# Fourier mixing stage rewritten to use the half-spectrum symmetry of real input, with sum and difference passes on the vector and scalar engines

A Trainium2 kernel in raw Bass, reviewed for correctness before it was run.

## The reference

~~~python
import jax, jax.numpy as jnp
from jax import lax
import numpy as np
D_MODEL = 2048
BATCH = 1
SEQ = 256
DEPTH = 2
CTX_LEN = 256
GRID_W = 64
HEAD_DIM = 128
N_HEADS = (D_MODEL // 2) // HEAD_DIM
N_KV_HEADS = N_HEADS // 4
GQA_GROUP = N_HEADS // N_KV_HEADS
Q_WIDTH = N_HEADS * HEAD_DIM
KV_WIDTH = N_KV_HEADS * HEAD_DIM
N_FOURIER_GROUPS = 4
FOURIER_WIDTH = D_MODEL // 2
FOURIER_GROUP_DIM = FOURIER_WIDTH // N_FOURIER_GROUPS
EVEN_IN_WIDTH = FOURIER_WIDTH + Q_WIDTH + 2 * KV_WIDTH
EVEN_MIX_WIDTH = FOURIER_WIDTH + Q_WIDTH
WINDOW = 128
BLOCK = 128
ATTN_SCALE = HEAD_DIM ** -0.5
ROPE_THETA = 10000.0
ROPE_AXIS_DIM = HEAD_DIM // 2
CONV_WIDTH = 3
CONV_DIM = D_MODEL
D_FF = 4 * D_MODEL
N_MOD = 6
NORM_EPS = 1e-6
NEG_INF = -1e30
kernel_name = "hybrid_fourier_swa_shortconv_dit"
def rmsnorm(t, gain):
    tf = t.astype(jnp.float32)
    tf = tf * lax.rsqrt(jnp.mean(tf * tf, axis=-1, keepdims=True) + NORM_EPS)
    return tf.astype(t.dtype) * gain
def modulate(t, gain, shift, scale):
    return rmsnorm(t, gain) * (1 + scale) + shift
def axial_rope_tables(n_tok):
    rows = n_tok // GRID_W
    row = jnp.repeat(jnp.arange(rows, dtype=jnp.float32), GRID_W)
    col = jnp.tile(jnp.arange(GRID_W, dtype=jnp.float32), rows)
    inv_freq = ROPE_THETA ** (-jnp.arange(0, ROPE_AXIS_DIM, 2, dtype=jnp.float32) / ROPE_AXIS_DIM)
    ang = jnp.stack([row[:, None] * inv_freq, col[:, None] * inv_freq], axis=1)
    return jnp.cos(ang), jnp.sin(ang)
def apply_axial_rope(t, cos, sin):
    b, n, h, _ = t.shape
    tf = t.astype(jnp.float32).reshape(b, n, h, 2, 2, ROPE_AXIS_DIM // 2)
    t1, t2 = tf[..., 0, :], tf[..., 1, :]
    cs, sn = cos[None, :, None], sin[None, :, None]
    out = jnp.stack([t1 * cs - t2 * sn, t2 * cs + t1 * sn], axis=-2)
    return out.reshape(b, n, h, HEAD_DIM).astype(t.dtype)
def to_heads(t, n_heads):
    return t.reshape(t.shape[0], t.shape[1], n_heads, HEAD_DIM)
def fourier_mix(u):
    b, n, _ = u.shape
    ug = u.astype(jnp.float32).reshape(b, n, N_FOURIER_GROUPS, FOURIER_GROUP_DIM)
    y = jnp.fft.fft2(ug, axes=(1, 3)).real * (n * FOURIER_GROUP_DIM) ** -0.5
    return y.reshape(b, n, FOURIER_WIDTH).astype(u.dtype)
def sink_logits(sink):
    return sink.astype(jnp.float32).reshape(N_KV_HEADS, GQA_GROUP, 1, 1)
def sink_softmax(scores, sink_l):
    m = sink_l
    for s in scores:
        m = jnp.maximum(m, s.max(axis=-1, keepdims=True))
    exps = [jnp.exp(s - m) for s in scores]
    den = jnp.exp(sink_l - m)
    for e in exps:
        den = den + e.sum(axis=-1, keepdims=True)
    return [e / den for e in exps]
def band_blocks(t):
    b, n = t.shape[:2]
    tb = t.reshape(b, n // BLOCK, BLOCK, N_KV_HEADS, HEAD_DIM)
    tp = jnp.pad(tb, ((0, 0), (1, 1), (0, 0), (0, 0), (0, 0)))
    return jnp.concatenate([tp[:, :-2], tp[:, 1:-1], tp[:, 2:]], axis=2)
def window_attention(q, k, v, k_ctx, v_ctx, sink):
    b, n = q.shape[:2]
    nb = n // BLOCK
    qb = q.reshape(b, nb, BLOCK, N_KV_HEADS, GQA_GROUP, HEAD_DIM)
    kb, vb = band_blocks(k), band_blocks(v)
    s_loc = jnp.einsum('bnqkgd,bnskd->bnkgqs', qb, kb, preferred_element_type=jnp.float32) * ATTN_SCALE
    s_ctx = jnp.einsum('bnqkgd,bckd->bnkgqc', qb, k_ctx, preferred_element_type=jnp.float32) * ATTN_SCALE
    qi = jnp.arange(BLOCK)[:, None]
    kj = jnp.arange(3 * BLOCK)[None, :]
    kpos = (jnp.arange(nb)[:, None, None] - 1) * BLOCK + kj
    valid = (jnp.abs(kj - BLOCK - qi) <= WINDOW) & (kpos >= 0) & (kpos < n)
    s_loc = jnp.where(valid[None, :, None, None], s_loc, NEG_INF)
    p_loc, p_ctx = sink_softmax([s_loc, s_ctx], sink_logits(sink))
    o = (jnp.einsum('bnkgqs,bnskd->bnqkgd', p_loc.astype(v.dtype), vb)
         + jnp.einsum('bnkgqc,bckd->bnqkgd', p_ctx.astype(v.dtype), v_ctx))
    return o.reshape(b, n, Q_WIDTH)
def context_attention(q_c, k_c, v_c, sink):
    b, m = q_c.shape[:2]
    qg = q_c.reshape(b, m, N_KV_HEADS, GQA_GROUP, HEAD_DIM)
    s = jnp.einsum('bqkgd,bckd->bkgqc', qg, k_c, preferred_element_type=jnp.float32) * ATTN_SCALE
    (p,) = sink_softmax([s], sink_logits(sink))
    o = jnp.einsum('bkgqc,bckd->bqkgd', p.astype(v_c.dtype), v_c)
    return o.reshape(b, m, Q_WIDTH)
def split_even(p):
    return jnp.split(p, [FOURIER_WIDTH, FOURIER_WIDTH + Q_WIDTH, FOURIER_WIDTH + Q_WIDTH + KV_WIDTH], axis=-1)
def short_conv_mix(u, w_in, conv_w, w_out):
    gb, gc, xv = jnp.split(u @ w_in, 3, axis=-1)
    z = gc * xv
    zp = jnp.pad(z, ((0, 0), (1, 1), (0, 0)))
    y = conv_w[0] * zp[:, :-2] + conv_w[1] * zp[:, 1:-1] + conv_w[2] * zp[:, 2:]
    return (gb * y) @ w_out
def sq_relu_mlp(u, w1, w2):
    return jnp.square(jax.nn.relu(u @ w1)) @ w2
def setup_inputs(seed: int = 0) -> dict:
    key = jax.random.key(seed)
    ks = jax.random.split(key, 16)
    n_att = (DEPTH + 1) // 2
    n_conv = DEPTH // 2
    def nrm(k, shape, fan_in):
        return jax.random.normal(k, shape, jnp.float32) * fan_in ** -0.5
    return {
        "x": jax.random.normal(ks[0], (BATCH, SEQ, D_MODEL), jnp.float32),
        "c": jax.random.normal(ks[1], (BATCH, D_MODEL), jnp.float32),
        "ctx": jax.random.normal(ks[2], (BATCH, CTX_LEN, D_MODEL), jnp.float32),
        "c_ctx": jax.random.normal(ks[3], (D_MODEL,), jnp.float32),
        "w_mod": nrm(ks[4], (DEPTH, D_MODEL, N_MOD * D_MODEL), D_MODEL),
        "b_mod": 0.01 * jax.random.normal(ks[5], (DEPTH, N_MOD * D_MODEL), jnp.float32),
        "norm_gains": 1.0 + 0.01 * jax.random.normal(ks[6], (DEPTH, 4, D_MODEL), jnp.float32),
        "att_w_in": nrm(ks[7], (n_att, D_MODEL, EVEN_IN_WIDTH), D_MODEL),
        "att_sink": jax.random.normal(ks[8], (n_att, N_HEADS), jnp.float32),
        "att_w_out": nrm(ks[9], (n_att, EVEN_MIX_WIDTH, D_MODEL), EVEN_MIX_WIDTH),
        "conv_w_in": nrm(ks[10], (n_conv, D_MODEL, 3 * CONV_DIM), D_MODEL),
        "conv_w": nrm(ks[11], (n_conv, CONV_WIDTH, CONV_DIM), CONV_WIDTH),
        "conv_w_out": nrm(ks[12], (n_conv, CONV_DIM, D_MODEL), CONV_DIM),
        "mlp_w1": nrm(ks[13], (DEPTH, D_MODEL, D_FF), D_MODEL),
        "mlp_w2": nrm(ks[14], (DEPTH, D_FF, D_MODEL), D_FF),
    }
def reference(x, c, ctx, c_ctx, w_mod, b_mod, norm_gains, att_w_in, att_sink, att_w_out,
              conv_w_in, conv_w, conv_w_out, mlp_w1, mlp_w2):
    n_tok = x.shape[1]
    cos, sin = axial_rope_tables(n_tok)
    silu_c = jax.nn.silu(c)
    silu_cc = jax.nn.silu(c_ctx)
    h_ctx = ctx
    for l in range(DEPTH):
        g = norm_gains[l]
        is_attn = l % 2 == 0
        ctx_update = any(j % 2 == 0 for j in range(l + 1, DEPTH))
        sh_m, sc_m, gt_m, sh_f, sc_f, gt_f = [t[:, None] for t in
                                              jnp.split(silu_c @ w_mod[l] + b_mod[l], N_MOD, axis=-1)]
        if is_attn or ctx_update:
            csh_m, csc_m, cgt_m, csh_f, csc_f, cgt_f = jnp.split(silu_cc @ w_mod[l] + b_mod[l], N_MOD, axis=-1)
        ux = modulate(x, g[0], sh_m, sc_m)
        if is_attn:
            a = l // 2
            w_in, w_out, sink = att_w_in[a], att_w_out[a], att_sink[a]
            uc = modulate(h_ctx, g[0], csh_m, csc_m)
            if ctx_update:
                f_c, q_c, k_c, v_c = split_even(uc @ w_in)
            else:
                k_c, v_c = jnp.split(uc @ w_in[:, FOURIER_WIDTH + Q_WIDTH:], 2, axis=-1)
            k_c, v_c = to_heads(k_c, N_KV_HEADS), to_heads(v_c, N_KV_HEADS)
            f_x, q_x, k_x, v_x = split_even(ux @ w_in)
            q_x = apply_axial_rope(to_heads(q_x, N_HEADS), cos, sin)
            k_x = apply_axial_rope(to_heads(k_x, N_KV_HEADS), cos, sin)
            v_x = to_heads(v_x, N_KV_HEADS)
            attn_x = window_attention(q_x, k_x, v_x, k_c, v_c, sink)
            mix_x = jnp.concatenate([fourier_mix(f_x), attn_x], axis=-1) @ w_out
            if ctx_update:
                attn_c = context_attention(to_heads(q_c, N_HEADS), k_c, v_c, sink)
                mix_c = jnp.concatenate([fourier_mix(f_c), attn_c], axis=-1) @ w_out
        else:
            m = l // 2
            mix_x = short_conv_mix(ux, conv_w_in[m], conv_w[m], conv_w_out[m])
            if ctx_update:
                mix_c = short_conv_mix(modulate(h_ctx, g[0], csh_m, csc_m), conv_w_in[m], conv_w[m], conv_w_out[m])
        x = x + gt_m * rmsnorm(mix_x, g[1])
        x = x + gt_f * rmsnorm(sq_relu_mlp(modulate(x, g[2], sh_f, sc_f), mlp_w1[l], mlp_w2[l]), g[3])
        if ctx_update:
            h_ctx = h_ctx + cgt_m * rmsnorm(mix_c, g[1])
            h_ctx = h_ctx + cgt_f * rmsnorm(sq_relu_mlp(modulate(h_ctx, g[2], csh_f, csc_f), mlp_w1[l], mlp_w2[l]), g[3])
    return x
_drawn_inputs = setup_inputs
def setup_inputs(seed=0):
    import zlib
    import numpy as np
    out = dict(_drawn_inputs(seed))
    spreads = {}
    factors = {'b_mod': 2.704, 'norm_gains': 3.884, 'att_sink': 8.0}
    for name, (base, spread) in spreads.items():
        noise = np.random.default_rng([zlib.crc32(name.encode()), seed]).standard_normal(out[name].shape)
        drawn = base * np.exp(spread * noise) if base else spread * noise
        out[name] = __import__('jax').numpy.asarray(drawn.astype(out[name].dtype))
    for name, factor in factors.items():
        out[name] = (out[name] * factor).astype(out[name].dtype)
    return out
~~~

## The kernel before

This version passed the check below.

Parts that the change does not touch are left out, as marked.

~~~python
from contextlib import ExitStack
import concourse.bass as bass
from concourse import mybir
F32 = mybir.dt.float32
F32R = mybir.dt.float32r
ALU = mybir.AluOpType
ACT = mybir.ActivationFunctionType
AX_X = mybir.AxisListType.X
RADD = bass.bass_isa.ReduceOp.add
P = 128
D = 2048
T = 256
KC = D // P
GW = 512
SLOTS = 4
CPS = 2
SL = KC // CPS
HEADS, KV_HEADS, HD = 8, 2, 128
GQA = HEADS // KV_HEADS
FG = 4
D_FF = 4 * D
SCALE = float(HD) ** -0.5
EPS_COL, SEL_COL, TAB_FIRST, TAB_W = 256, 258, 260, 2052
HALF = D // 2
UNIT = KC
START_SLABS = 4 * KC
START_F = 3 * KC
EARLY = 8
START_SLOTS = SLOTS + EARLY
PG_Q, PG_KV, PG_F, PG_WO = 0, 2, 3, 5
ATT_COLS = (1024, 1536, 2048, 0, 512)
PG_MLP = (9, 57)
PG_CONV, PG_CO = 41, 53
W_KV, W_F = 2 * SL, 3 * SL
def slab_of(pg):
    return SL * pg
UNITS = [(0, 4, 0), (0, 4, 1), (0, 3, 0), (0, 2, 0), (0, 2, 1), (0, 3, 1), (0, 5, 0),
         (1, 0, 0), (1, 0, 1), (1, 1, 0), (1, 1, 1), (1, 2, 0), (0, 5, 1), (1, 2, 1),
         (1, 4, 0), (1, 4, 1), (1, 3, 0), (1, 3, 1), (1, 5, 0), (1, 5, 1)]
MIX_UNITS = (2, 3)
LATE_UNIT, LATE_SLOTS = 4, 3
ACT_PAIRS = (1, 3, 5)
DVE_FIRST = 2
POOL_FIRST = 5
COLUMN_UNITS = (5, 17)
GATES = (3, 4, 6, 11, 12, 13, 18, 19)
U_WO, U_MLP0, U_CO, U_MLP1 = 5, 6, 17, 18
PAIRS = KC // 2
UNIT_AT = ((0,), (1,), (), (), (), (2,), (3,), ())
UNIT_EARLY = ((0, ((0,), (1,), (), (2,), (), (3,), (4,), ())), (5, ((0,), (1,), (), (2,), (), (3,), (4,), ())),
# ... lines 51 to 71 left out
def backbone_program(nc, x_in, c_in, ctx_in, c_ctx, w_mod, b_mod, gains, att_w_in, sink, att_w_out,
                     conv_w_in, conv_w, conv_w_out, mlp_w1, mlp_w2, tables, out):
    with ExitStack() as ctx:
        def sb(name, shape, dt=F32):
            return ctx.enter_context(nc.sbuf_tensor(name, shape, dt))
        def sem(name):
            return ctx.enter_context(nc.semaphore(name))
        x = sb("x", [P, 2, D])
        u = sb("u", [P, KC, 2 * T], F32R)
        with nc.sbuf_tensor("early", [P, EARLY, 1024], F32) as early:
# ... lines 82 to 107 left out
        ps = ctx.enter_context(nc.psum_tensor("ps", [P, 8, 512], F32))
# ... lines 109 to 122 left out
        fin = yf[:, 2048:4096].rearrange("p (a n) -> p a n", a=2)
        qh = fq[:, 0:8, :]
        prob = [yf[:, 512 * i:512 * i + 512] for i in range(2)]
        probT = [ff[:, 2048 + 1024 * i:3072 + 1024 * i].rearrange("p (k q) -> p k q", k=4) for i in range(2)]
        row = (red[:, :], acc[:, 1, :])
        mix_row = (red[:, :], ff[:, 0:HALF])
        late_sum = early[:, LATE_SLOTS, :]
        first_row = diag[:, 2, :]
        yt = yf.rearrange("p (a d) -> p a d", a=2)
        ucs = (tuple(yf[:, 1024 + GW * m:1024 + GW * (m + 1)] for m in range(2)),
               tuple(tmp[m][:, :, :].rearrange("p c t -> p (c t)") for m in range(2)))
        whole = [tmp[a][:, :, :].rearrange("p c t -> p (c t)") for a in range(2)]
        gate = (kv[:, :], ff[:, 0:D], kv[:, :], ff[:, 0:D])
        bias_row = tab[:, 1028:2052]
        sqj = [ff[:, 2048 + GW * i:2048 + GW * (i + 1)] for i in range(4)]
        mt = [fq[:, 8 + 2 * i:10 + 2 * i, :] for i in range(2)]
        yy, zz, xz = (st[:, 8 * i:8 * i + 8] for i in range(3))
        yy2, zz2, xz2 = (st[:, 24 + 2 * i:26 + 2 * i] for i in range(3))
        sd_y, r_y, sd_x, r_x, n_x, part, n_c, sd_c, r_c = (st[:, 30 + 2 * i:32 + 2 * i] for i in range(9))
        tsum = [fq[:, 8 + 2 * i:10 + 2 * i, :] for i in range(2)]
        relu2 = [fq[:, 12 + 2 * i:14 + 2 * i, :] for i in range(2)]
        cgc = fq[:, 0:4, :]
        zpad = ff[:, 1024:1024 + 4 * (T + 2)].rearrange("p (m t) -> p m t", m=4)
        cy = ff[:, 2056:3080].rearrange("p (m t) -> p m t", m=4)
        tab_landed, small_landed, x_landed, ctx_landed = (sem(n) for n in (
            "tab_landed", "small_landed", "x_landed", "ctx_landed"))
        w_landed = [sem(f"w_landed{i}") for i in range(SLOTS)]
        start_landed = [sem(f"start_landed{i}") for i in range(START_SLOTS)]
        m_landed = [sem(f"m_landed{i}") for i in range(2)]
        mix_landed = [sem(f"mix_landed{i}") for i in range(SLOTS)]
        late_landed = [sem(f"late_landed{i}") for i in range(LATE_SLOTS)]
# ... lines 154 to 167 left out
            "sq_ready", "sd_ready", "rstd_ready", "diag_ready", "u_t"))
        ysq_ready, yg_ready, zsq_ready, xz_ready, sums_ready, n_step, x_step = (sem(n) for n in (
            "ysq_ready", "yg_ready", "zsq_ready", "xz_ready", "sums_ready", "n_step", "x_step"))
        first_scaled, x_scaled, act_shifted = sem("first_scaled"), sem("x_scaled"), sem("act_shifted")
        rows_landed, gs_ready, u_shifted, u_hi, u_ready, n_sums = (sem(n) for n in (
            "rows_landed", "gs_ready", "u_shifted", "u_hi", "u_ready", "n_sums"))
        c_shifted, c_hi, c_ready = (sem(n) for n in ("c_shifted", "c_hi", "c_ready"))
        rope_swapped, rope_step, rope_done = (sem(n) for n in ("rope_swapped", "rope_step", "rope_done"))
        v_ready = sem("v_ready")
        s_done, masked, max_ready, negm_ready, p_ready, den_ready, rden_ready, pn_ready = (sem(n) for n in (
            "s_done", "masked", "max_ready", "negm_ready", "p_ready", "den_ready", "rden_ready", "pn_ready"))
        pt_done, pt_copied, pv_done, o_hi, o_ready = (sem(n) for n in (
            "pt_done", "pt_copied", "pv_done", "o_hi", "o_ready"))
        fa_done, fa_copied, fb_done, fb_hi, f_ready = (sem(n) for n in (
            "fa_done", "fa_copied", "fb_done", "fb_hi", "f_ready"))
        relu2_ready, h_hi, h_ready = (sem(n) for n in ("relu2_ready", "h_hi", "h_ready"))
        z_edges, z_ready, conv_step = (sem(n) for n in ("z_edges", "z_ready", "conv_step"))
        cv_ready, v_hi, conv_ready = sem("cv_ready"), sem("v_hi"), sem("conv_ready")
        out_stored = sem("out_stored")
        def start_slot(w):
            return w % START_SLOTS if w < START_F else SLOTS + (w - START_F) % EARLY
        def start_slab(w):
            i = start_slot(w)
            return raw[:, i, :] if i < SLOTS else early[:, i - SLOTS, :]
        def start_rounds(w):
            return w // START_SLOTS + 1 if w < START_F else START_F // START_SLOTS + (w - START_F) // EARLY + 1
        def modc_col(what, which):
            return modc[:, what, :].rearrange("p (c w) -> p c w", w=2)[:, :, which:which + 1]
        def left(slot, half):
            return ps[:, 4 * slot + 2 * half:4 * slot + 2 * half + 2, 0:T]
        def right(slot, half):
            return ps[:, 4 * slot + 2 * half:4 * slot + 2 * half + 2, T:2 * T]
        def two_tiles(bank):
            return ps[:, bank, :].rearrange("p (c t) -> p c t", c=2)
        def row_of(pg, a):
# ... lines 203 to 209 left out
        def _(sp):
            def rows(t):
                return t.rearrange("(c p) -> c p", p=P)
            stage = acc[:, 0, :]
            sp.dma_start(tab[:, 0:TAB_FIRST], tables[:, 0:TAB_FIRST]).then_inc(tab_landed, 16)
            sp.dma_start(stage[0:16, 0:128], rows(c_in.rearrange("a d -> (a d)"))).then_inc(small_landed, 16)
            sp.dma_start(stage[16:32, 0:128], rows(c_ctx)).then_inc(small_landed, 16)
# ... lines 217 to 269 left out
            def load_rows(j, half):
# ... lines 271 to 275 left out
                sp.dma_start(bias_row,
                             b_mod[l, col:col + HALF].unsqueeze(0).broadcast_to([P, HALF])).then_inc(rows_landed, 16)
            def gate_rows(un):
                sp.wait_ge(mod_ready, un)
# ... lines 280 to 284 left out
            def mix_pair(n):
                for i in (2 * n, 2 * n + 1):
                    if i >= SLOTS:
                        sp.wait_ge(mix_used, i - (SLOTS - 1))
                    un, k = MIX_UNITS[i // UNIT], i % UNIT
                    sp.dma_start(early[:, i % SLOTS, :], w_mod[0, k * P:(k + 1) * P, mcol(un):mcol(un) + HALF]
# ... lines 291 to 293 left out
            for w in range(SLOTS, SL):
                att_slab(w)
            sp.dma_start(tab[:, TAB_FIRST:TAB_W], tables[:, TAB_FIRST:TAB_W]).then_inc(tab_landed, 16)
            first_unit_slab(0)
            first_unit_slab(1)
# ... lines 299 to 363 left out
        def _(pe):
# ... lines 365 to 460 left out
            def token_group(pg, slot, src, slab_waits, closing=False, order=tuple(range(SL)), src2=None):
# ... lines 462 to 475 left out
                def slab_waits_all(s):
                    pe.wait_ge(lo_ready, w0 + (s + 1))
                    if slab_waits is not None:
                        slab_waits(s)
                for s in range(SL - SLOTS if closing else SL):
# ... lines 481 to 544 left out
            def mix_slab(n):
# ... lines 546 to 549 left out
                for half in range(2):
                    tile = 32 * ((k + 2 * half) % 4)
                    last = pe.matmul(ps[tile:tile + 32, 6 + half, :], crs[:, k, :],
                                     early[:, n % SLOTS, half * 512:(half + 1) * 512], start=(k < 4),
                                     stop=(k >= KC - 4), tile_position=(0, tile))
                last.then_inc(mix_used, 1)
            def scores(un):
                hd, qt = divmod(un, 2)
                if un == 0:
                    pe.wait_ge(rope_done, 5)
                    pe.wait_ge(kv_copied, 1)
                if un >= 2:
# ... lines 562 to 573 left out
                last.then_inc(pt_done, 1)
            def values(hd):
                pe.wait_ge(pt_copied, 2 * hd + 2)
                if hd >= 1:
                    pe.wait_ge(o_ready, hd)
                for kt in range(4):
                    last = pe.matmul(ps[:, 3, (hd % 2) * T:(hd % 2 + 1) * T],
                                     v[:, kt, (hd // GQA) * HD:(hd // GQA + 1) * HD], probT[hd % 2][:, kt, :],
                                     start=(kt == 0), stop=(kt == 3))
                last.then_inc(pv_done, 1)
            def token_dft(g):
                pe.wait_ge(sum_done, sums_before(PG_F) + 2 * (g // 2 + 1))
                if g == 0:
                    pe.wait_ge(sum_done, sums_before(PG_F) + 4)
                else:
                    pe.wait_ge(fa_copied, 4 * g)
                for m in range(2):
                    for a in range(2):
                        last = pe.matmul(ps[:, 4 + m, :], fin[:, a, g * T + m * P:g * T + (m + 1) * P], dft[:, a, :],
                                         start=(a == 0), stop=(a == 1))
                    last.then_inc(fa_done, 1)
            def channel_dft(g):
                pe.wait_ge(fa_copied, 4 * g + 4)
                if g < 2:
                    pe.wait_ge(p_ready, 2 * HEADS - 1 + g)
                else:
                    pe.wait_ge(f_ready, g - 1)
                for m in range(2):
                    for i in range(4):
                        trig, kc = divmod(i, 2)
                        last = pe.matmul(ps[:, g % 2, m * T:(m + 1) * T],
                                         dft[:, kc, trig * T + m * P:trig * T + (m + 1) * P],
                                         ucs[g % 2][kc][:, trig * T:(trig + 1) * T], start=(i == 0), stop=(i == 3))
                last.then_inc(fb_done, 1)
            def unit_columns(un):
                src, pick = ((acc[:, 0, :], ones[:, 0:2]), (acc[:, 1, :], ones[:, 0:2]), (mix_row[0], sel))[un]
                for c in range(KC // 2):
                    last = pe.matmul(ps[:, 6, 16 * un + 2 * c:16 * un + 2 * c + 2], src[:, c * P:(c + 1) * P],
                                     pick, start=True, stop=True)
                if un == 2:
                    last.then_inc(columns_done, 1)
            for t in range(24):
                if t < 2 * SL:
                    fourier_slab(t)
                else:
                    stage_dft, g = DFT_ORDER[t - 2 * SL]
                    (channel_dft if stage_dft else token_dft)(g)
                if 0 <= t - 4 < 2 * HEADS:
# ... lines 622 to 628 left out
                if t == 21:
                    pe.wait_ge(mix_copied, 2)
                    pe.wait_ge(m_used, UNIT)
                if t == 22:
                    pe.wait_ge(m_used, DVE_FIRST * UNIT)
                if t >= 21:
                    unit_columns(t - 21)
# ... lines 636 to 640 left out
            def sum_columns(un):
                pe.wait_ge(m_used, first_slab(un) + UNIT)
                pe.wait_ge(mod_ready, un)
                for c in range(KC // 2):
# ... lines 645 to 647 left out
            def out_waits(s):
# ... lines 649 to 655 left out
                if s >= SL // 2:
                    pe.wait_ge(f_ready, s - SL // 2 + 1)
                if s == SL // 2 + 1:
                    pe.wait_ge(mod_ready, 3)
                    pe.wait_ge(late_used, UNIT)
                    spread_gate(1, 6)
            for i in range(4):
# ... lines 663 to 737 left out
        def _(act):
# ... lines 739 to 755 left out
            act.wait_ge(small_copied, 1)
            act.activation(sg[:, :], cT, ACT.Exp, scale=-1.0).then_inc(silu_exp, 1)
            act.wait_ge(silu_step, 3)
            act.wait_ge(crs_zero, 1)
            act.activation(crs[:, :, 0:2], cs[:, :].rearrange("p (w k) -> p k w", w=2), ACT.Copy).then_inc(crs_ready, 1)
            def square_rows(n, src, total):
                act.activation(ff[:, n % 2 * D:(n % 2 + 1) * D], src, ACT.Square, accum_out=total).then_inc(sq_ready, 1)
            def root(dst, total):
                act.activation(dst, total, ACT.Sqrt, bias=eps, scale=1.0 / D).then_inc(sd_ready, 1)
            def copy_row(hv):
                act.wait_ge(start_used, UNIT * (hv + 1))
                if hv == 1:
                    act.wait_ge(small_t, 1)
# ... lines 769 to 771 left out
                act.activation(row[hv % 2].rearrange("p (m n) -> p m n", m=2), ps[:, bank:bank + 2, :],
                               ACT.Copy).then_inc(row_copied, 1)
            act.wait_ge(ctx_landed, 16)
            for a in range(2):
# ... lines 776 to 784 left out
            for i in range(8):
                act.wait_ge(ctx_t, i + 1)
                act.activation(fq[:, 2 * i:2 * i + 2, :], two_tiles(6 + i % 2), ACT.Copy).then_inc(ctx_copied, 1)
            for hv in range(3):
                copy_row(hv)
            for s in range(SLOTS):
                hi(s, s)
            def pair_high(n, src):
                b = n % PAIRS
                act.wait_ge(u_shifted, n + 1)
                act.activation(u[:, 2 * b:2 * b + 2, 0:T], src, ACT.Copy).then_inc(u_hi, 1)
            for b in range(PAIRS):
                if b == SLOTS:
# ... lines 798 to 801 left out
            def context_high(b):
# ... lines 803 to 808 left out
                act.wait_ge(c_shifted, b + 1)
                act.activation(h[:, 4 * b:4 * b + 4, 0:T], fq[:, 4 * b:4 * b + 4, :], ACT.Copy).then_inc(c_hi, 1)
            def right_halves(pg, slot, step_q=0):
                for half in range(2):
# ... lines 813 to 816 left out
                    if pg >= 1:
                        act.wait_ge(sum_done, step_q * 16 + (sums_before(pg) + half - (1 if pg > PG_KV + 1 else 2)
                                                             if pg > PG_KV else 2 * pg + half - 1))
                    act.activation(tmp[half][:, :, :], right(slot, half), ACT.Copy).then_inc(b_copied, 1)
            def rope_swap(r):
                act.wait_ge(sum_done, 1 + r)
                if r >= 2:
                    act.wait_ge(rope_done, r - 1)
                for a, b in ((0, 32), (32, 0), (64, 96), (96, 64)):
                    last = act.activation(qsw[r % 2][a:a + 32], qs[r % 2][b:b + 32], ACT.Copy)
# ... lines 827 to 842 left out
            act.wait_ge(slab_used, W_KV + SL)
            act.activation(kT[:, :, T:2 * T], two_tiles(1), ACT.Copy).then_inc(kv_copied, 1)
            rope_swap(4)
            act.activation(sg[:, 0:1], sg[:, 0:1], ACT.Exp)
            for i in range(2):
                act.activation(v[:, 2 * i:2 * i + 2, :], two_tiles(2 + i), ACT.Copy).then_inc(v_ready, 1)
            def probabilities(un):
                hd = un // 2
# ... lines 851 to 856 left out
            def normalized(un):
                act.wait_ge(p_ready, un + 1)
                act.wait_ge(rden_ready, un + 1)
                act.activation(prob[un % 2], prob[un % 2], ACT.Copy, scale=sm[:, 4, un:un + 1]).then_inc(pn_ready, 1)
            def probs_turned(un):
                hd, qt = divmod(un, 2)
                act.wait_ge(pt_done, un + 1)
                if hd >= 2:
                    act.wait_ge(pv_done, hd - 1)
                act.activation(probT[hd % 2][:, :, qt * P:(qt + 1) * P],
                               ps[:, 2, :].rearrange("p (k q) -> p k q", k=4), ACT.Copy).then_inc(pt_copied, 1)
            def token_transformed(g):
                if g >= 2:
                    act.wait_ge(fb_done, g - 1)
                for m in range(2):
                    act.wait_ge(fa_done, 2 * g + m + 1)
                    for trig, sign in ((0, 1.0), (1, -1.0)):
                        act.activation(ucs[g % 2][m][:, trig * T:(trig + 1) * T], ps[:, 4 + m, trig * T:(trig + 1) * T],
                                       ACT.Copy, scale=sign / T).then_inc(fa_copied, 1)
            def fourier_high(g):
                act.wait_ge(fb_done, g + 1)
                act.activation(u[:, 2 * g:2 * g + 2, 0:T], two_tiles(g % 2), ACT.Copy).then_inc(fb_hi, 1)
            def o_high(hd):
                act.wait_ge(pv_done, hd + 1)
                act.activation(h[:, 8 + hd, 0:T], ps[:, 3, (hd % 2) * T:(hd % 2 + 1) * T], ACT.Copy).then_inc(o_hi, 1)
            def copy_mix_row(i):
                act.wait_ge(mix_used, UNIT * (i + 1))
                act.activation(mix_row[i].rearrange("p (m n) -> p m n", m=2), ps[:, 6:8, :],
                               ACT.Copy).then_inc(mix_copied, 1)
            for t in range(25):
                if t in MIX_COPIES:
                    copy_mix_row(MIX_COPIES.index(t))
                if t <= 16:
                    hi(W_F + 3 + t, (3 + t) % SLOTS)
                if 0 <= t - 3 < 2 * HEADS:
                    probabilities(t - 3)
                if 0 <= t - 5 < 2 * HEADS:
# ... lines 894 to 902 left out
            def take_rows(j, pg, i, rows=(0, 1)):
                for a in rows:
# ... lines 905 to 908 left out
                    if i:
                        act.wait_ge(yg_ready, 8 * j + 2 * (i - 1) + a + 1)
                        act.wait_ge(ysq_ready, 8 * j + 2 * (i - 1) + a + 1)
                    act.activation(whole[a], row_of(pg, a), ACT.Copy).then_inc(sum_done, 1)
            def row_squares(j, pg, i, rows=(0, 1)):
                for a in rows:
# ... lines 915 to 949 left out
            def boundary(j, w0, shift):
# ... lines 951 to 962 left out
                def high(b):
                    if b in ACT_PAIRS:
                        act.wait_ge(act_shifted, 3 * j + (b + 1) // 2)
                    else:
                        act.wait_ge(u_shifted, shifts_through(j, b))
                    act.activation(u[:, 2 * b:2 * b + 2, 0:T], mt[b % 2], ACT.Copy).then_inc(u_hi, 1)
                def scale_x(g):
                    for a in range(2):
# ... lines 971 to 990 left out
            def mlp(l):
                pg0, n0 = PG_MLP[l], 32 * l
                def h_high(q, i):
                    def f():
                        for half in range(2):
                            act.wait_ge(relu2_ready, q * 8 + (n0 + 2 * i + half + 1))
                            act.activation(h[:, 4 * i + 2 * half:4 * i + 2 * half + 2, 0:T], relu2[half],
                                           ACT.Copy).then_inc(h_hi, 1)
                    return f
                def halves(q, i):
# ... lines 1001 to 1043 left out
        def _(dve):
# ... lines 1045 to 1159 left out
            def diagonals(d0, r):
                dve.tensor_scalar(diag[:, d0, :], ident, r[:, 0:1], None, ALU.mult)
                dve.tensor_scalar(diag[:, d0 + 1, :], ident, r[:, 1:2], None, ALU.mult).then_inc(diag_ready, 1)
            def both(a):
                return a.unsqueeze(2).broadcast_to([P, KC, 2])
            def pairs(a):
                return a.rearrange("p (c w) -> p c w", w=2)
            def mixer_vector(what, col, c0, n):
                turned = ps[:, 5 if what and not c0 else 4, 32 * what + 2 * c0:32 * what + 2 * (c0 + n)].rearrange("p (c r) -> p c r", r=2)
                bias = bT[:, col + c0:col + c0 + n].unsqueeze(2).broadcast_to([P, n, 2])
                dve.tensor_tensor(pairs(modc[:, what, 2 * c0:2 * (c0 + n)]), turned, bias, ALU.add).then_inc(modc_step, 1)
            def shift_pair(n, gs, shift, dst, src):
                b = n % PAIRS
# ... lines 1173 to 1176 left out
            def pair_low(n, src):
                b = n % PAIRS
                dve.wait_ge(u_hi, n + 1)
                dve.tensor_tensor(u[:, 2 * b:2 * b + 2, T:2 * T], src, u[:, 2 * b:2 * b + 2, 0:T],
                                  ALU.subtract).then_inc(u_ready, 1)
            def start_shift(b):
                yb = y[:, 2 * b:2 * b + 2, :]
# ... lines 1184 to 1191 left out
            for i in range(8):
                dve.wait_ge(x_t, i + 1)
                dve.tensor_copy(y[:, 2 * i:2 * i + 2, :], two_tiles(6 + i % 2)).then_inc(x_copied, 1)
            dve.wait_ge(row_t, 2)
            mixer_vector(0, KC, 0, KC)
            dve.wait_ge(modc_step, 1)
            dve.scalar_tensor_tensor(out=pairs(modc[:, 0, :]), in0=pairs(modc[:, 0, :]), scalar=1.0,
                                     in1=both(gT[:, 0:KC]), op0=ALU.add, op1=ALU.mult).then_inc(modc_step, 1)
            for s in range(SLOTS):
                lo(s, s)
# ... lines 1202 to 1219 left out
            def context_low(b):
                c = fq[:, 4 * b:4 * b + 4, :]
                dve.wait_ge(c_hi, b + 1)
                dve.tensor_tensor(h[:, 4 * b:4 * b + 4, T:2 * T], c, h[:, 4 * b:4 * b + 4, 0:T],
                                  ALU.subtract).then_inc(c_ready, 1)
            def add_halves(pg, slot, half, dst):
                dve.wait_ge(b_copied, copies_before(pg) + half + 1)
                dve.tensor_tensor(dst, left(slot, half), tmp[half][:, :, :], ALU.add).then_inc(sum_done, 1)
            def rope(r, dst):
                dve.wait_ge(sum_done, 1 + r)
# ... lines 1230 to 1234 left out
                dve.wait_ge(rope_step, 2 * r + 2)
                dve.tensor_tensor(dst, qs[r % 2], qsw[r % 2], ALU.add).then_inc(rope_done, 1)
            def query_group(i):
                for s in range(SL):
                    if s == 3:
                        for half in range(2):
                            if i:
                                dve.wait_ge(rope_done, half + 1)
                            add_halves(i, i % 2, half, qs[half])
                    lo(SL * (i + 1) + s, s % SLOTS)
# ... lines 1245 to 1259 left out
            dve.wait_ge(slab_used, W_KV + SL)
            dve.wait_ge(rope_done, 3)
            dve.tensor_copy(qs[0], two_tiles(0)).then_inc(sum_done, 1)
            rope(4, kT[:, :, 0:T])
            dve.tensor_scalar(first_row, ones, sel[:, 0:1], None, ALU.mult).then_inc(first_row_ready, 1)
            def row_max(un):
                hd, qt = divmod(un, 2)
                dve.wait_ge(s_done, un + 1)
                far = ps[:, un % 2, (1 - qt) * P:(2 - qt) * P]
                dve.tensor_tensor(far, far, masks[qt], ALU.add).then_inc(masked, 1)
                dve.wait_ge(masked, un + 1)
                dve.tensor_reduce(sm[:, 0, un:un + 1], ps[:, un % 2, :], AX_X, ALU.max).then_inc(max_ready, 1)
                dve.wait_ge(max_ready, un + 1)
                dve.tensor_scalar(sm[:, 1, un:un + 1], sm[:, 0, un:un + 1], -SCALE, nsink[:, 1, hd:hd + 1],
                                  ALU.mult, ALU.min).then_inc(negm_ready, 1)
            def denominator(un):
                dve.wait_ge(p_ready, un + 1)
                col = slice(un, un + 1)
                dve.tensor_tensor(sm[:, 4, col], sm[:, 3, col], sm[:, 2, col], ALU.add).then_inc(den_ready, 1)
                dve.wait_ge(den_ready, un + 1)
                dve.reciprocal(sm[:, 4, col], sm[:, 4, col]).then_inc(rden_ready, 1)
            def o_low(hd):
                dve.wait_ge(o_hi, hd + 1)
                dve.tensor_tensor(h[:, 8 + hd, T:2 * T], ps[:, 3, (hd % 2) * T:(hd % 2 + 1) * T], h[:, 8 + hd, 0:T],
                                  ALU.subtract).then_inc(o_ready, 1)
            def fourier_low(g):
                dve.wait_ge(fb_hi, g + 1)
                dve.tensor_tensor(u[:, 2 * g:2 * g + 2, T:2 * T], two_tiles(g % 2),
                                  u[:, 2 * g:2 * g + 2, 0:T], ALU.subtract).then_inc(f_ready, 1)
            def take_fourier(i):
                pg = PG_F + i
                for a in range(2):
                    if a == 0:
                        dve.wait_ge(half_done, halves_before(pg) + 1)
                    else:
                        dve.wait_ge(slab_used, slab_of(pg) + SL)
                    dve.tensor_copy(fin[:, a, i * GW:(i + 1) * GW], ps[:, 4 + a, :]).then_inc(sum_done, 1)
            def finish_first():
                dve.wait_ge(columns_done, 1)
                for un in range(3):
                    col = unit_col(un)
                    dve.tensor_tensor(vt[:, col:col + KC // 2],
                                      ps[:, 6, 16 * un:16 * un + 16].rearrange("p (c w) -> p c w", w=2)[:, :, 0],
                                      bT[:, col:col + KC // 2], ALU.add).then_inc(mod_ready, 1)
            for t in range(25):
                if t in (SL, 2 * SL):
                    take_fourier(t // SL - 1)
                if 0 <= t - 3 < 2 * HEADS:
                    row_max(t - 3)
                if t <= 16:
                    lo(W_F + 3 + t, (3 + t) % SLOTS)
                if 0 <= t - 3 < 2 * HEADS:
                    denominator(t - 3)
                if t < 21:
                    first_unit_slab(11 + t)
                if t >= 8 and t % 2 == 0 and t // 2 - 4 < HEADS:
                    o_low(t // 2 - 4)
                if 0 <= t - 2 * SL < 2 * FG and DFT_ORDER[t - 2 * SL][0]:
                    fourier_low(DFT_ORDER[t - 2 * SL][1])
                for k in LATE_AT.get(t, ()):
                    late_unit_slab(k)
            finish_first()
            def gate_units(j):
                return ((3, 4), (6, 12), (11, 13), (18, 19))[j]
            def take_row(pg, i, a):
                if a == 0:
                    dve.wait_ge(half_done, halves_before(pg) + 1)
                else:
                    dve.wait_ge(slab_used, slab_of(pg) + SL)
                dve.tensor_tensor(whole[a], row_of(pg, a), yt[:, a, i * GW:(i + 1) * GW], ALU.add).then_inc(sum_done, 1)
            def gate_row(j, pg, i, a):
                cols = slice(i * GW, (i + 1) * GW)
                n = 8 * j + 2 * i + a
                dve.wait_ge(mod_ready, gate_units(j)[i // 2] + 1)
                dve.wait_ge(sum_done, sums_before(pg) + a + 1)
                dve.tensor_tensor(yt[:, a, cols], whole[a], gate[j][:, cols], ALU.mult).then_inc(yg_ready, 1)
                if j < 3:
# ... lines 1337 to 1368 left out
            def x_piece(j, g, a):
                cols = slice(g * GW, (g + 1) * GW)
                dve.scalar_tensor_tensor(out=x[:, a, cols], in0=yt[:, a, cols], scalar=r_y[:, a:a + 1],
                                         in1=x[:, a, cols], op0=ALU.mult, op1=ALU.add).then_inc(x_step, 1)
            def row_norm(j, a):
                col = slice(a, a + 1)
                n, r = 2 + 4 * j + (2 * a if j < 3 else a), r_y[:, col]
                dve.wait_ge(ysq_ready, 8 * j + a + 7)
                dve.tensor_reduce(yy2[:, col], yy[:, 4 * a:4 * a + 4], AX_X, ALU.add).then_inc(sums_ready, 1)
                if j < 3:
                    dve.wait_ge(zsq_ready, 8 * j + a + 7)
                    dve.wait_ge(xz_ready, 8 * j + a + 7)
                    dve.tensor_reduce(st[:, 26:30].rearrange("p (n a) -> p n a", a=2)[:, :, a],
                                      st[:, 8:24].rearrange("p (n a i) -> p n a i", n=2, a=2)[:, :, a, :], AX_X,
                                      ALU.add).then_inc(n_sums, 1)
                dve.wait_ge(yg_ready, 8 * j + a + 7)
                reciprocal_root(n + 1, r, sd_y[:, col])
# ... lines 1386 to 1389 left out
                dve.wait_ge(n_sums, 2 * j + a + 1)
                dve.tensor_scalar(part[:, col], zz2[:, col], r, xz2[:, col], ALU.mult, ALU.add).then_inc(n_step, 1)
                dve.wait_ge(n_step, 4 * j + 2 * a + 1)
                dve.tensor_scalar(n_x[:, col], part[:, col], r, n_x[:, col], ALU.mult, ALU.add).then_inc(n_step, 1)
                x_piece(j, 0, a)
                reciprocal_root(n + 2, r_x[:, col], sd_x[:, col])
# ... lines 1396 to 1403 left out
            last_stage(0, PG_WO, out_units(U_WO), slab_of(PG_MLP[0]), False, ((3,), (4,), ()))
            def boundary(j, scale, gain, shift, w0):
                dve.wait_ge(mod_ready, MOD_NEEDED[j])
                dve.scalar_tensor_tensor(out=der[:, :], in0=vt[:, scale:scale + KC], scalar=1.0,
                                         in1=gT[:, gain:gain + KC], op0=ALU.add, op1=ALU.mult).then_inc(gs_ready, 1)
                dve.wait_ge(gs_ready, j + 1)
                gs, sh = der[:, :].unsqueeze(2), vt[:, shift:shift + KC].unsqueeze(2)
# ... lines 1411 to 1560 left out
            def low_v(t):
                def f():
                    for half in range(2):
# ... lines 1564 to 1566 left out
                        dve.tensor_tensor(h[:, c:c + 2, T:2 * T], cgc[:, 2 * half:2 * half + 2, :],
                                          h[:, c:c + 2, 0:T], ALU.subtract).then_inc(conv_ready, 1)
                return f
            for t in range(4):
# ... lines 1571 to 1582 left out
        def _(pool):
# ... lines 1584 to 1586 left out
            for un in range(POOL_FIRST, len(UNITS)):
                if un in COLUMN_UNITS:
                    pool.wait_ge(columns_done, 2 + COLUMN_UNITS.index(un))
                    pool.memset(acc[:, un % 2, :], 0.0).then_inc(acc_zeroed, 1)
                    continue
                pool.wait_ge(m_used, first_slab(un) + UNIT)
                if un == 13:
                    pool.wait_ge(slab_used, slab_of(PG_CONV + 2))
# ... lines 1595 to 1600 left out
OUT_ORDER = tuple((s + SL // 2) % SL for s in range(SL))
DFT_ORDER = ((0, 0), (0, 1), (1, 0), (0, 2), (1, 1), (0, 3), (1, 2), (1, 3))
MIX_COPIES = (10, 18)
LATE_AT = {18: (0, 1), 19: (2, 3), 20: (4, 5), 21: (6, 7, 8), 22: (9, 10, 11), 23: (12, 13, 14), 24: (15,)}
FIRST_SLABS = (((), (), (), (), (0,), (), (), (1,)), ((2,), (3,), (4,), (5,), (6,), (), (), (7,)))
FIRST_LOADS = {16: (2,), 19: (3,), 20: (4,), 21: (5,), 22: (6,), 23: (7,), 24: (8,), 27: (9,), 28: (10,), 29: (11,),
# ... lines 1607 to 1609 left out
LOAD_CTX, LOAD_X = 3, 5
PE_TURN_CTX, PE_TURN_X, PE_TURN_ROWS = 8, 20, 1
PE_FIRST = (54, 56, 58, 60)
def conv_unit(i):
    return 14 + i // 4, 4 * (i % 4)
MOD_NEEDED = (5, 11, 17)
LATE_COLUMNS = {0: U_WO, 2: U_CO}
def shape_tables():
# ... lines 1618 to 1620 left out
    t[:, 0:128] = np.eye(P)
    t[:, 128:256] = 1
    tok = np.arange(T)
    inv_freq = f(10000.0) ** (-np.arange(0, 64, 2, dtype=f) / f(64))
    for p in range(P):
        axis, second, i = p // 64, (p % 64) // 32, p % 32
        pos = (tok // 64, tok % 64)[axis].astype(f)
        ang = pos * inv_freq[i]
        t[p, 260:516] = np.cos(ang)
        t[p, 516:772] = np.sin(ang) if second else -np.sin(ang)
    q, k = np.arange(P)[:, None], np.arange(P)[None, :]
    t[:, 772:900] = np.where(k <= q, 0, -1e30)
    t[:, 900:1028] = np.where(q <= k, 0, -1e30)
    i = np.arange(T)
    ang = 2 * np.pi * ((i[:, None] * i[None, :]) % T) / T
    dft = np.concatenate([np.cos(ang), np.sin(ang)], axis=1).astype(f)
    t[:, 1028:2052] = dft.reshape(2, P, 2 * T).transpose(1, 0, 2).reshape(P, 4 * T)
    t[:, EPS_COL] = 1e-6
    for w in range(2):
        t[:, SEL_COL + w] = np.arange(P) % 32 == w
    return t
_INS = ["x", "c", "ctx", "c_ctx", "w_mod", "b_mod", "norm_gains", "att_w_in", "att_sink", "att_w_out", "conv_w_in",
        "conv_w", "conv_w_out", "mlp_w1", "mlp_w2"]
def kernel(**inputs):
    import numpy as _np
    import concourse.bacc as _bacc
    from concourse import mybir as _mybir
    from concourse.bass_utils import run_bass_kernel_spmd as _run
    nc = _bacc.Bacc("TRN2", target_bir_lowering=False, num_devices=1)
    arrays = {f"in_{n}_dram": _np.ascontiguousarray(inputs[n]) for n in _INS}
    arrays["tables_dram"] = shape_tables()
    args = [nc.dram_tensor(n, a.shape, _mybir.dt.from_np(a.dtype), kind="ExternalInput").ap()
            for n, a in arrays.items()]
    args.append(nc.dram_tensor("out_0_dram", (1, T, D), F32, kind="ExternalOutput").ap())
# ... lines 1655 to 1658 left out
~~~

## The change

The token DFT of a real signal is determined by its cosines at 0..128 and its sines at 1..127. The change therefore computes 256 columns where it used to compute 512, and reorders the `dft` table so that those columns are contiguous. The channel DFT then leaves the sine product and the cosine product side by side in one PSUM bank. The full 256-token result is built as `even - odd` and as `even + odd` written in reverse, with tokens 0 and 128 copied directly, before the usual high/low split into `u`. This cuts PE work and ScalarE copying at the tail of the attention stage.

~~~diff
--- before.py
+++ after.py
@@ -134,8 +134,10 @@
         whole = [tmp[a][:, :, :].rearrange("p c t -> p (c t)") for a in range(2)]
         gate = (kv[:, :], ff[:, 0:D], kv[:, :], ff[:, 0:D])
         bias_row = tab[:, 1028:2052]
         sqj = [ff[:, 2048 + GW * i:2048 + GW * (i + 1)] for i in range(4)]
+        y_sum = [a.rearrange("p (m t) -> p m t", m=2) for a in (tab[:, 260:772], junk[:, :])]
+        odd = diag[:, 0:2, 0:P - 1]
         mt = [fq[:, 8 + 2 * i:10 + 2 * i, :] for i in range(2)]
         yy, zz, xz = (st[:, 8 * i:8 * i + 8] for i in range(3))
         yy2, zz2, xz2 = (st[:, 24 + 2 * i:26 + 2 * i] for i in range(3))
         sd_y, r_y, sd_x, r_x, n_x, part, n_c, sd_c, r_c = (st[:, 30 + 2 * i:32 + 2 * i] for i in range(9))
@@ -179,8 +181,9 @@
         pt_done, pt_copied, pv_done, o_hi, o_ready = (sem(n) for n in (
             "pt_done", "pt_copied", "pv_done", "o_hi", "o_ready"))
         fa_done, fa_copied, fb_done, fb_hi, f_ready = (sem(n) for n in (
             "fa_done", "fa_copied", "fb_done", "fb_hi", "f_ready"))
+        odd_copied, edges_copied, y_summed = (sem(n) for n in ("odd_copied", "edges_copied", "y_summed"))
         relu2_ready, h_hi, h_ready = (sem(n) for n in ("relu2_ready", "h_hi", "h_ready"))
         z_edges, z_ready, conv_step = (sem(n) for n in ("z_edges", "z_ready", "conv_step"))
         cv_ready, v_hi, conv_ready = sem("cv_ready"), sem("v_hi"), sem("conv_ready")
         out_stored = sem("out_stored")
@@ -585,26 +588,25 @@
                 pe.wait_ge(sum_done, sums_before(PG_F) + 2 * (g // 2 + 1))
                 if g == 0:
                     pe.wait_ge(sum_done, sums_before(PG_F) + 4)
                 else:
-                    pe.wait_ge(fa_copied, 4 * g)
+                    pe.wait_ge(fa_copied, 2 * g)
                 for m in range(2):
                     for a in range(2):
-                        last = pe.matmul(ps[:, 4 + m, :], fin[:, a, g * T + m * P:g * T + (m + 1) * P], dft[:, a, :],
-                                         start=(a == 0), stop=(a == 1))
+                        last = pe.matmul(ps[:, 4 + m, 0:T], fin[:, a, g * T + m * P:g * T + (m + 1) * P],
+                                         dft[:, a, 1:T + 1], start=(a == 0), stop=(a == 1))
                     last.then_inc(fa_done, 1)
             def channel_dft(g):
-                pe.wait_ge(fa_copied, 4 * g + 4)
+                pe.wait_ge(fa_copied, 2 * g + 2)
                 if g < 2:
                     pe.wait_ge(p_ready, 2 * HEADS - 1 + g)
                 else:
                     pe.wait_ge(f_ready, g - 1)
                 for m in range(2):
-                    for i in range(4):
-                        trig, kc = divmod(i, 2)
-                        last = pe.matmul(ps[:, g % 2, m * T:(m + 1) * T],
-                                         dft[:, kc, trig * T + m * P:trig * T + (m + 1) * P],
-                                         ucs[g % 2][kc][:, trig * T:(trig + 1) * T], start=(i == 0), stop=(i == 3))
+                    for col, lo_n, hi_n in ((P + m * P, P - 1, T), (3 * P * m, 0, P - 1)):
+                        for kc in range(2):
+                            last = pe.matmul(ps[:, g % 2, m * T + lo_n:m * T + hi_n], dft[:, kc, col:col + P],
+                                             ucs[g % 2][kc][:, lo_n:hi_n], start=(kc == 0), stop=(kc == 1))
                 last.then_inc(fb_done, 1)
             def unit_columns(un):
                 src, pick = ((acc[:, 0, :], ones[:, 0:2]), (acc[:, 1, :], ones[:, 0:2]), (mix_row[0], sel))[un]
                 for c in range(KC // 2):
@@ -869,14 +871,26 @@
                 if g >= 2:
                     act.wait_ge(fb_done, g - 1)
                 for m in range(2):
                     act.wait_ge(fa_done, 2 * g + m + 1)
-                    for trig, sign in ((0, 1.0), (1, -1.0)):
-                        act.activation(ucs[g % 2][m][:, trig * T:(trig + 1) * T], ps[:, 4 + m, trig * T:(trig + 1) * T],
-                                       ACT.Copy, scale=sign / T).then_inc(fa_copied, 1)
+                    act.activation(ucs[g % 2][m][:, 0:T], ps[:, 4 + m, 0:T], ACT.Copy,
+                                   scale=1.0 / T).then_inc(fa_copied, 1)
             def fourier_high(g):
                 act.wait_ge(fb_done, g + 1)
-                act.activation(u[:, 2 * g:2 * g + 2, 0:T], two_tiles(g % 2), ACT.Copy).then_inc(fb_hi, 1)
+                if g:
+                    act.wait_ge(y_summed, 2 * g)
+                act.activation(odd, two_tiles(g % 2)[:, :, 0:P - 1], ACT.Copy).then_inc(odd_copied, 1)
+                if g == 0:
+                    act.wait_ge(rope_done, 5)
+                if g == 1:
+                    act.wait_ge(mix_used, UNIT * len(MIX_UNITS))
+                if g >= 2:
+                    act.wait_ge(f_ready, g - 1)
+                act.activation(y_sum[g % 2][:, :, 0:P + 1:P], two_tiles(g % 2)[:, :, P - 1:T:P],
+                               ACT.Copy).then_inc(edges_copied, 1)
+                act.wait_ge(edges_copied, g + 1)
+                act.wait_ge(y_summed, 2 * g + 2)
+                act.activation(u[:, 2 * g:2 * g + 2, 0:T], y_sum[g % 2], ACT.Copy).then_inc(fb_hi, 1)
             def o_high(hd):
                 act.wait_ge(pv_done, hd + 1)
                 act.activation(h[:, 8 + hd, 0:T], ps[:, 3, (hd % 2) * T:(hd % 2 + 1) * T], ACT.Copy).then_inc(o_hi, 1)
             def copy_mix_row(i):
@@ -1281,11 +1295,20 @@
             def o_low(hd):
                 dve.wait_ge(o_hi, hd + 1)
                 dve.tensor_tensor(h[:, 8 + hd, T:2 * T], ps[:, 3, (hd % 2) * T:(hd % 2 + 1) * T], h[:, 8 + hd, 0:T],
                                   ALU.subtract).then_inc(o_ready, 1)
+            def fourier_sums(g):
+                even = two_tiles(g % 2)[:, :, P:T - 1]
+                dve.wait_ge(odd_copied, g + 1)
+                if g == 1:
+                    dve.wait_ge(mix_used, UNIT * len(MIX_UNITS))
+                if g >= 2:
+                    dve.wait_ge(f_ready, g - 1)
+                dve.tensor_tensor(y_sum[g % 2][:, :, 1:P], even, odd, ALU.subtract).then_inc(y_summed, 1)
+                dve.tensor_tensor(y_sum[g % 2][:, :, T - 1:P:-1], even, odd, ALU.add).then_inc(y_summed, 1)
             def fourier_low(g):
                 dve.wait_ge(fb_hi, g + 1)
-                dve.tensor_tensor(u[:, 2 * g:2 * g + 2, T:2 * T], two_tiles(g % 2),
+                dve.tensor_tensor(u[:, 2 * g:2 * g + 2, T:2 * T], y_sum[g % 2],
                                   u[:, 2 * g:2 * g + 2, 0:T], ALU.subtract).then_inc(f_ready, 1)
             def take_fourier(i):
                 pg = PG_F + i
                 for a in range(2):
@@ -1313,12 +1336,15 @@
                 if t < 21:
                     first_unit_slab(11 + t)
                 if t >= 8 and t % 2 == 0 and t // 2 - 4 < HEADS:
                     o_low(t // 2 - 4)
-                if 0 <= t - 2 * SL < 2 * FG and DFT_ORDER[t - 2 * SL][0]:
-                    fourier_low(DFT_ORDER[t - 2 * SL][1])
+                turned = DFT_ORDER[t - 2 * SL][1] if 0 <= t - 2 * SL < 2 * FG and DFT_ORDER[t - 2 * SL][0] else None
+                if turned is not None:
+                    fourier_sums(turned)
                 for k in LATE_AT.get(t, ()):
                     late_unit_slab(k)
+                if turned is not None:
+                    fourier_low(turned)
             finish_first()
             def gate_units(j):
                 return ((3, 4), (6, 12), (11, 13), (18, 19))[j]
             def take_row(pg, i, a):
@@ -1632,9 +1658,9 @@
     t[:, 772:900] = np.where(k <= q, 0, -1e30)
     t[:, 900:1028] = np.where(q <= k, 0, -1e30)
     i = np.arange(T)
     ang = 2 * np.pi * ((i[:, None] * i[None, :]) % T) / T
-    dft = np.concatenate([np.cos(ang), np.sin(ang)], axis=1).astype(f)
+    dft = np.concatenate([np.sin(ang[:, :P]), np.cos(ang), np.sin(ang[:, P:])], axis=1).astype(f)
     t[:, 1028:2052] = dft.reshape(2, P, 2 * T).transpose(1, 0, 2).reshape(P, 4 * T)
     t[:, EPS_COL] = 1e-6
     for w in range(2):
         t[:, SEL_COL + w] = np.arange(P) % 32 == w
~~~

## The check

The check is the build for the chip, then a run in the instruction-level simulator with its race detector on. The run must end, and the outputs must be finite and agree with the reference within bounds. The ways it can end:

A. it passes
B. a data race: two accesses to the same memory (SBUF, PSUM or DRAM) that nothing orders, a PSUM bank conflict among them
C. a semaphore race: a wait that different increments can meet, or an increment or clear that is not ordered with a wait and can change what the wait sees
D. deadlock or hang: instructions wait on each other for ever, whether the build finds the cycle, the simulator stops, or the run times out
E. NaN or inf turns up in an output or on the way
F. wrong values: finite, but they differ from the reference by more than the check allows
G. a read of memory that was never written or still holds another tile's data, or an access out of bounds
H. the build refuses the kernel: no space, an operand or instruction that the hardware rules do not allow, or a check of the builder such as low-precision accumulation
I. the chip stops the program with an error

## The review, before the run

**Index algebra.** The table row is now sin 0..127, cos 0..255, sin 128..255. `dft[:, a, 1:T + 1]` gives sin 1..127 in outputs 0..126 and cos 0..128 in outputs 127..255.
- In `channel_dft`, `P + m * P` selects cos block m. `3 * P * m` selects column 0 or 384, which is sin block m.
- `even` is columns 128..254, or C[1..127]. `odd` is S[1..127].
- C−S goes to 1..127. `T - 1:P:-1` is 255 down to 129, 127 elements, and takes C+S. The edges take columns 127 and 255 to 0 and 128.
- The old `-1/T` sign moved into the subtraction. The values are right.

**PSUM groups.** Each bank holds four accumulation groups. They run one after another and each closes before the next `start`, so clearing the bank's bits harms nothing. Visible operands look like plain fp32, so widths 127 and 129 should be legal.

**Counts.**
- `fa_copied` now rises by 2 per group, and the waits became `2 * g` and `2 * g + 2`.
- `y_summed` rises by 2 per group, and the waits are `2 * g` and `2 * g + 2`.
- `odd_copied` and `edges_copied` rise by 1. `fb_hi` and `f_ready` keep their totals of 4. Each new semaphore has one incrementing engine.

**Reused SBUF.**
- `odd` lies in `diag`. PE's earlier reads precede `fb_done`, and the next overwrite waits for `y_summed`.
- `y_sum[0]` covers the rope tables. ACT waits for `rope_done` 5, and DVE is ordered through the scores.
- `y_sum[1]` is `junk`. The `mix_used` wait of 32 suggests that it shares storage with `crs` (16×32 = 512 columns), but the declaration is not shown.
- Reuse at g ≥ 2 waits for `f_ready` g−1, which follows both readers.
- ACT's edge elements and DVE's interior elements are disjoint.

**Progress.** ACT now waits on DVE inside `fourier_high`. At t=18 DVE runs `o_low(5)` before `fourier_sums(0)`. If ACT's omitted lines ran `fourier_high(0)` before `o_high(5)` in the same trip, the two would lock. The natural order, matching DVE's, is `o_high` first. The late slabs now sit between the sums and the low part, and nothing visible makes them depend on `fourier_low`.

**Build.** The negative-step slice relies on the access-pattern class accepting it. The Vector engine itself allows a step of −1.

**Least trusted place: bank g%2 between ACT and DVE.** ACT copies `odd` out of the bank and fires `odd_copied`. It then issues the edge copy from the same bank: `two_tiles(g % 2)[:, :, P - 1:T:P]`.

DVE waits only for `dve.wait_ge(odd_copied, g + 1)` and reads `even` from that bank. `edges_copied` is waited on by ACT alone, so nothing orders the edge read against the two DVE reads. ACT's later `y_summed` wait comes after the edge copy.

For g=0, `rope_done` 5 was met long before, so ACT's edge copy and DVE's subtract start together on bank 0, all 128 partitions. The other groups repeat this on banks 1, 0 and 1.

The columns differ and both are reads, but the Trainium skill's PSUM page says that any two engines on one bank and quadrant collide, ScalarE read against VectorE read included. It says to guard by bank rather than by address.

The visible old code kept this rule. `o_low` follows `o_hi`, `fourier_low` followed `fb_hi`, and `values` waits `o_ready` although it alternates halves of bank 3. This is the first visible spot where ACT and DVE read one bank with no order. If the race detector's bank rule counts reads against reads, it fires at g=0. If it needs a write, the version probably passes.

Firing `odd_copied` only after the edge copy, or having DVE wait on `edges_copied`, would close it.

Chances: A 34%, B 46%, C 2%, D 8%, E 1%, F 3%, G 1%, H 4%, I 1%.

Forecast: B

## The result

The version failed with a data race.

~~~text
PsumBankConflict: PSUM bank conflict (core 0): DVE READ(ps) and the earlier Activation READ(ps) both use PSUM bank 0, partitions 0-31, and nothing orders them: the earlier instruction is Activation instruction #196 and engine DVE is only synchronized with Activation instructions through #195. Two engines may not access one 2048-byte PSUM bank within the same 32-partition quadrant at the same time, reads included and whether or not their bytes overlap (here partitions 0-127 on Activation and 0-127 on DVE): the bank is one single-ported RAM per partition and the hardware does not arbitrate. On trn2 the NEFF runs to completion and NRT reports TRAINIUM_NC_ERROR_TYPE_PSUM_COLLISION (NRT_EXEC_COMPLETED_WITH_ERR, code 1004), a colliding read can return corrupted data and a colliding Activation or DVE write is mostly dropped; measured for every pairing of a PE write, an Activation read or write and a DVE read or write in one block, clean across quadrants and across banks. Order the two with a semaphore wait, or put them on different banks. (neuron-cc's scheduler fences such pairs, in a pass concourse does not run; Tile serializes the accesses to each PSUM bank.)
Prior Instruction I-14122 : ACT Activation wait:S[rope_done]>=5 out=[dt.float32@tab_set+260:[[2052, 128], [128, 4]]] in=[dt.float32@ps_set+127:[[4096, 128], [128, 4]], 0, 1, 0] func=ActivationFunctionType.Copy  update:S[edges_copied]++1
Current Instruction I-17899 : DVE TensorTensor wait:S[odd_copied]>=1 out=[dt.float32@tab_set+261:[[2052, 128], [256, 2], [1, 127]]] in=[dt.float32@ps_set+128:[[4096, 128], [256, 2], [1, 127]], dt.float32@diag_set:[[512, 128], [128, 2], [1, 127]]] op=AluOpType.subtract  update:S[y_summed]++1
~~~

## The repair

A later version passed the same check. Against the failing version:

~~~diff
--- before.py
+++ after.py
@@ -1293,18 +1293,19 @@
                 dve.wait_ge(den_ready, un + 1)
                 dve.reciprocal(sm[:, 4, col], sm[:, 4, col]).then_inc(rden_ready, 1)
             def o_low(hd):
                 dve.wait_ge(o_hi, hd + 1)
                 dve.tensor_tensor(h[:, 8 + hd, T:2 * T], ps[:, 3, (hd % 2) * T:(hd % 2 + 1) * T], h[:, 8 + hd, 0:T],
                                   ALU.subtract).then_inc(o_ready, 1)
             def fourier_sums(g):
                 even = two_tiles(g % 2)[:, :, P:T - 1]
                 dve.wait_ge(odd_copied, g + 1)
+                dve.wait_ge(edges_copied, g + 1)
                 if g == 1:
                     dve.wait_ge(mix_used, UNIT * len(MIX_UNITS))
                 if g >= 2:
                     dve.wait_ge(f_ready, g - 1)
                 dve.tensor_tensor(y_sum[g % 2][:, :, 1:P], even, odd, ALU.subtract).then_inc(y_summed, 1)
                 dve.tensor_tensor(y_sum[g % 2][:, :, T - 1:P:-1], even, odd, ALU.add).then_inc(y_summed, 1)
             def fourier_low(g):
                 dve.wait_ge(fb_hi, g + 1)
                 dve.tensor_tensor(u[:, 2 * g:2 * g + 2, T:2 * T], y_sum[g % 2],
~~~

## Why

The fault is a missing order between ScalarE and VectorE on one PSUM bank, in the new pair `fourier_high` and `fourier_sums`.

In `fourier_high(g)` the ACT queue reads bank `g % 2` twice. The first read copies `two_tiles(g % 2)[:, :, 0:P - 1]` into `odd` and increments `odd_copied`. The second copies `two_tiles(g % 2)[:, :, P - 1:T:P]` into `y_sum[g % 2]` and increments `edges_copied`.

In `fourier_sums(g)` the DVE waits with `dve.wait_ge(odd_copied, g + 1)`. It then reads `even` from the same bank, in a subtract and then in an add. That wait covers the first ACT read only.

The one wait on `edges_copied` stands on the ACT side. ACT's wait `act.wait_ge(y_summed, 2 * g + 2)` comes after the edge copy in ACT's queue, so it does not hold the edge copy back from the DVE reads.

The tool message is this case at g = 0:
- The ACT instruction carries `wait:S[rope_done]>=5`, which `fourier_high` places only under `if g == 0:`. It updates `edges_copied`.
- Its input starts at column 127 and steps by 128 for four elements: 127, 255, 383 and 511. These are the edge columns of both 256-column tiles in bank 0.
- The DVE instruction carries `wait:S[odd_copied]>=1`, reads two runs of 127 columns from 128, and has `op=AluOpType.subtract`.
- The tool says that DVE is synchronized through ACT instruction #195 while the edge copy is #196. By the code, the copy just before the edge copy is the one that fires `odd_copied`.

The wait for `rope_done` 5 keeps nothing apart. The fifth rope, `rope(4, ...)`, stands before the attention loop in the DVE's own code. Once `odd` is copied, both engines are free to read bank 0. Their columns differ, but the rule goes by bank and quadrant, and both cover all 128 partitions.

The version before the change had no such gap. ACT read the bank once, and `fourier_low` waited on `fb_hi` before its own read.

The repair is one line, `dve.wait_ge(edges_copied, g + 1)`, placed before both sums. ACT increments `edges_copied` once per group on the edge copy itself, so the value g + 1 means that ACT's last PSUM read of that group has finished. ACT's final copy into `u` reads `y_sum`, not PSUM.

Reuse of the bank was already ordered. For g = 2, ACT waits for `y_summed` 4, and PE's `channel_dft(2)` waits for `f_ready` 1. The line therefore cures the overlap and does not only quiet the detector. It closes no cycle: the edge copy waits on nothing that `fourier_sums` of the same group produces, and the repaired version ran to the end.

Nothing else changed and that version passed. The new `dft` layout, the 127 and 129 column matmuls, the reversed slice, the semaphore counts and the sharing of `junk` and `tab` therefore had no part in the failure.

By the code, groups 1 to 3 had the same gap. Only g = 0 was reported, so no run shows the others. The evidence also does not show whether the values would have been right if the failing version had been allowed to continue.

## On a chip

Yes, it can do harm whenever the two reads overlap in time: the Trainium skill's PSUM page reports a collision error and wrong data for a ScalarE read against a VectorE read on one bank and quadrant, even at disjoint columns, and the tool message says the same. Those measurements used long overlapping streams, while this edge copy reads four elements per partition, so how often it would strike here is not shown.

## The review in hindsight

The review was right in cause, engines, bank and group. The deciding step was to list which ACT instructions read the bank and compare that list with the DVE's single wait: "DVE waits only for `dve.wait_ge(odd_copied, g + 1)` and reads `even` from that bank. `edges_copied` is waited on by ACT alone".

It also closed the two tempting ways out. It noted that ACT's `y_summed` wait comes too late in the queue, and that `rope_done` 5 was met long before.

Its open question was whether the detector counts two reads as a conflict, and the message answers that with "reads included". One of the two cures it proposed, a DVE wait on `edges_copied`, is the line that the repair adds. Its lesser suspicions, a lock around `o_high` and a refusal of the negative-step slice, were closed when the repaired version passed. No real flaw shows in the reasoning.

## What to carry to other kernels

When a change splits one engine's read of one PSUM bank and quadrant into several instructions, check that the other engine's access there is ordered against all of them, the last included, and not only against the one whose data it needs. Read against read at disjoint columns still conflicts between ScalarE and VectorE on one bank and quadrant, so order accesses by bank as well as by data dependence. A semaphore waited on only by the engine that raises it does not by itself give the other engines any order.
